# A change to a kernel

A Trainium2 kernel in raw Bass. Each change is traced through the code before it is run; then its result is given, and at the end why.

## The inputs

From the reference program:

~~~python
D_MODEL = 1024
BATCH = 1
SEQ = 512
DEPTH = 2
N_MIXERS = 2
N_A_LAYERS = (DEPTH + 1) // 2
N_B_LAYERS = DEPTH // 2
EPS = 1e-6
HG_HEADS = 6
HG_KDIM = 128
HG_VDIM = 128
HG_CHUNK = 64
HG_F = HG_HEADS * HG_KDIM
HG_V = HG_HEADS * HG_VDIM
MLA_HEADS = 6
MLA_Q_LORA = 384
MLA_KV_LORA = 256
MLA_NOPE = 128
MLA_ROPE = 64
MLA_QK = MLA_NOPE + MLA_ROPE
MLA_VDIM = 128
ROPE_THETA = 10000.0
Q_BLOCK = 128
MEM_LEN = 256
MEM_HEADS = 4
MEM_HDIM = 64
MEM_W = MEM_HEADS * MEM_HDIM
MIX_W = 768
OUT_W = MIX_W + MEM_W
HG_IN_W = 2 * HG_F + 2 * HG_V + MEM_W
MLA_IN_W = MLA_Q_LORA + MLA_KV_LORA + MLA_ROPE + MEM_W
D_FF = 2816
CONV_W = 3
DEPTH_2 = 1
CTX_LEN = 256
GRID_W = 64
W_CONV = 512
W_FNO = 512
N_FGROUPS = 4
N_HEADS = 8
HEAD_DIM = 64
W_ATTN = N_HEADS * HEAD_DIM
WIN_H = 8
WIN_W = 16
Q_BLOCK_W = 16
K_BLOCK_W = 2 * WIN_W
N_BRANCH = 3
NEG_INF = -1e30
D_IN = 4 * W_CONV + 2 * W_FNO + 4 * W_ATTN + N_BRANCH * D_MODEL
KV_LO = 4 * W_CONV + 2 * W_FNO + W_ATTN
def setup_inputs(seed=0):
    out = dict(first_inputs(seed))
    for name, value in second_inputs(seed + 1).items():
        if name != "x":
            out[name + "_2"] = value
    return out
def setup_inputs(seed=0):
    import zlib
    import numpy as np
    out = dict(_drawn_inputs(seed))
    spreads = {}
    factors = {'mix_norm_g': 3.416,
     'ffn_norm_g': 2.847,
     'mem_norm_g': 8.0,
     'mem_q_norm_g': 8.0,
     'mem_k_norm_g': 8.0,
     'conv_b': 2.941,
     'hg_lb_logits': 2.729,
     'hg_out_norm_g': 4.768,
     'mla_qa_norm_g': 8.0,
     'mla_kva_norm_g': 8.0,
     'mla_q_norm_g': 8.0,
     'mla_k_norm_g': 8.0,
     'ctx_2': 8.0,
     'c_ctx_2': 3.944,
     'norm_g_2': 5.454,
     'b_ada_2': 8.0,
     'b_in_2': 8.0,
     'b_conv_2': 64.0,
     'rpb_2': 200.0,
     'w_br_c_2': 2.769}
    for name, (base, spread) in spreads.items():
        noise = np.random.default_rng([zlib.crc32(name.encode()), seed]).standard_normal(out[name].shape)
        drawn = base * np.exp(spread * noise) if base else spread * noise
        out[name] = __import__('jax').numpy.asarray(drawn.astype(out[name].dtype))
    for name, factor in factors.items():
        out[name] = (out[name] * factor).astype(out[name].dtype)
    return out
~~~

## The kernel

This version passes the check below. Parts that the changes do not touch are left out, as marked.

~~~python
from contextlib import ExitStack
import numpy as np
import concourse.bass as bass
from concourse import mybir
from concourse.alu_op_type import AluOpType as ALU
F32, F32R, U32, I32 = mybir.dt.float32, mybir.dt.float32r, mybir.dt.uint32, mybir.dt.int32
ACT = mybir.ActivationFunctionType
AX = mybir.AxisListType.X
P, T, D, KC = 128, 512, 1024, 8
NMEM = 256
FF = 2816
FC = FF // P
# ... lines 13 to 19 left out
S_M = S_Z0 + 6
S_Z0B = S_M + 4
S_O0 = S_Z0B + 7
S_U0 = S_O0 + 4
# ... lines 24 to 71 left out
def build(nc, dr, out):
# ... lines 73 to 75 left out
    def at(name, off, shape, dt=F32):
        return nc.alloc_sbuf_tensor_at(name, shape, dt, offset=off)
# ... lines 78 to 158 left out
    ps = nc.alloc_psum_tensor("ps", [P, 8, T], F32)
# ... lines 160 to 170 left out
    with ExitStack() as ctx:
# ... lines 172 to 174 left out
        hi_ready, lo_ready = sem("hi_ready"), sem("lo_ready")
        used = sem("used")
        emptied = sem("emptied")
# ... lines 178 to 243 left out
        def _(sp):
# ... lines 245 to 247 left out
            def load(s, src):
                if s >= 2:
                    sp.wait_ge(lo_ready, s - 1)
                wd = src.shape[1]
                sp.dma_start(wraw[:, s % 2, 0:wd], src).then_inc(raw_ready[s % 2], 16)
            def load_many(s0, n, dram):
# ... lines 254 to 258 left out
                with sp.Fori(0, (n - i0) // 2) as i:
                    for u in range(2):
                        s = s0 + i0 + u
                        src = dram[bass.ds(2 * i + (i0 + u), 1), :, :].rearrange("a p n -> (a p) n")
                        sp.wait_ge(lo_ready, 2 * i + (s - 1))
# ... lines 264 to 270 left out
            with sp.Fori(0, (S_O0 - 3) // 2) as i:
                for u in range(2):
                    src = dr["w0"][bass.ds(2 * i + (2 + u), 1), :, :].rearrange("a p n -> (a p) n")
                    sp.wait_ge(lo_ready, 2 * i + (1 + u))
                    sp.dma_start(wraw[:, u, :], src).then_inc(raw_ready[u], 16)
            load(S_O0 - 1, dr["w0"][S_O0 - 1])
            for s0, dram in ((S_O0, "w0b"), (S_D0, "wd0"), (S_Z1, "w1"), (S_D1, "wd1"), (S_QKV, "w2")):
# ... lines 278 to 284 left out
        def _(pe):
            mm = nc.tensor.matmul
            def three(o, wsl, asl, K, moving_w=False):
                for k in range(K):
                    for n, (a, b) in enumerate(((0, 0), (0, 1), (1, 0))):
                        l, r = (wsl(a, k), asl(b, k)) if not moving_w else (asl(b, k), wsl(a, k))
                        last = mm(o, l, r, start=(k == 0 and n == 0), stop=(k == K - 1 and n == 2))
                return last
            def wv(par, cols, width=256, off=0, n=P):
                return lambda a, k: (whi, wlo)[a][:, par, k * cols + off:k * cols + off + n]
            def hv_(k0=0):
                return lambda a, k: (hh, hl)[a][:, k0 + k, :]
            def first_slot(S, q, ready=split_done, xh=hh, xl=hl):
                pe.wait_ge(lo_ready, S + 1)
                for k in range(8):
                    pe.wait_ge(ready, q + k + 1)
                    for b in range(2):
                        o, w_ = ps[:, 2 * (S % 2) + b, :], wv(S % 2, 256, off=b * P)
# ... lines 303 to 305 left out
                last.then_inc(used, 1)
# ... lines 307 to 310 left out
            def slot_loop(S, n, body, lead=1, q=None, early=False, raw=None):
# ... lines 312 to 314 left out
                if raw is not None:
                    raw_slot(S, *raw)
                    pe.wait_ge(emptied, S)
                    pe.wait_ge(lo_ready, S + 2)
                    body((S + 1) % 2).then_inc(used, 1)
                    i0 = 2
                elif q is not None:
                    first_slot(S, q)
                    if not i0:
                        pe.wait_ge(lo_ready, S + 2)
                        body((S + 1) % 2).then_inc(used, 1)
                        i0 = 2
                elif i0:
                    pe.wait_ge(lo_ready, S + 1)
                    body(S % 2).then_inc(used, 1)
# ... lines 330 to 332 left out
                if m == 1:
                    for u in range(2):
                        s = S + i0 + u
                        pe.wait_ge(emptied, max(s - lead, S - 1 if early else S))
                        pe.wait_ge(lo_ready, s + 1)
                        body(s % 2).then_inc(used, 1)
                    return
                with pe.Fori(0, m) as i:
                    for u in range(2):
                        s = S + i0 + u
                        pe.wait_ge(emptied, 2 * i + (s - lead))
                        pe.wait_ge(lo_ready, 2 * i + (s + 1))
                        body(s % 2).then_inc(used, 1)
            def plain(par, act=None, K=8):
                a = act or hv_()
                for b in range(2):
                    last = three(ps[:, 2 * par + b, :], wv(par, 256, off=b * P), a, K)
# ... lines 350 to 373 left out
            def out_slots(S, q, early=False, xh=hh, xl=hl):
# ... lines 375 to 380 left out
                pe.wait_ge(emptied, s - 1)
                pe.wait_ge(lo_ready, s + 1)
                for b in range(2):
                    three(ps[:, 2 * (s % 2) + b, :], wv(s % 2, 256, off=b * P),
                          lambda a, k: (xh, xl)[a][:, k, :], 8).then_inc((half_used, used)[b], 1)
            def mid_slot(s):
                if s > 1:
                    pe.wait_ge(emptied, s - 1)
                pe.wait_ge(lo_ready, s + 1)
                plain(s % 2).then_inc(used, 1)
            first_slot(S_Z0, 0, nx_lo)
            norm_sum(0)
            pe.wait_ge(m_in, 16)
            for n in range(4):
                pe.wait_ge(ev, 8 + n - 1)
                for j in range(4):
                    k, mt = 2 * n + j // 2, j % 2
                    last = nc.tensor.transpose(ps[:, 4 + n % 2, j * P:(j + 1) * P], mtok[:, mt, k * P:(k + 1) * P], cc("ident"))
                last.then_inc(tr, 1)
            pe.wait_ge(ada_cs, 1)
            for a in range(2):
                ada_slot(a)
            mid_slot(1)
            pe.wait_ge(msq_added, 8)
            mm(ps[:, 4, 0:NMEM], cc("ones"), msq[:, 2, :], start=True, stop=True).then_inc(sum_ready, 1)
            for a in range(2, 4):
                ada_slot(a)
            mid_slot(2)
            for a in range(4, 7):
                ada_slot(a)
            mid_slot(3)
            for a in range(7, 10):
                ada_slot(a)
            mid_slot(4)
            for a in range(10, 12):
                ada_slot(a)
            mid_slot(5)
            for tt in range(4):
                nc.tensor.transpose(ps[:, 5, 48 + tt:49 + tt], rstdn[0:1, tt * P:(tt + 1) * P], cc("ident")[0:1, 0:1])
            pe.wait_ge(ada_row, 6)
            for n in range(24):
                last = mm(ps[:, 5, 2 * n:2 * n + 2], arow[:, n // 2, n % 2 * P:n % 2 * P + P], cc("sel"), start=True, stop=True)
            last.then_inc(ada_t, 1)
            def mem_proj(l):
                def act(a, k):
                    return (mh, ml)[a][l][:, k, :]
                s = S_M + 2 * l
                pe.wait_ge(split_done, Q_MEM + 8 * l + 8)
                pe.wait_ge(emptied, s - 1)
                pe.wait_ge(lo_ready, s + 1)
                for b in range(2):
                    last = three(ps[:, 2 * (s % 2), b * NMEM:(b + 1) * NMEM], wv(s % 2, 256, off=b * P), act, 8)
                last.then_inc(used, 1)
                s += 1
                pe.wait_ge(emptied, s - 1)
                pe.wait_ge(lo_ready, s + 1)
                for mt in range(2):
                    last = three(ps[:, 2 * (s % 2), mt * NMEM:(mt + 1) * NMEM], wv(s % 2, 256, n=256),
                                 lambda a, k: act(a, k)[:, mt * P:(mt + 1) * P], 8, moving_w=True)
                last.then_inc(used, 1)
            mem_proj(0)
            mem_proj(1)
            pe.wait_ge(mod_ready, 1)
            def hn_sums(r, mats):
                if r >= 2:
                    pe.wait_ge(hn_rstd, r - 1)
                for j, m in enumerate(mats):
                    i = HN_AT[r] + j
                    pe.wait_ge(hn_sq, i + 1)
                    lhs, rhs = m(i)
                    mm(ps[:, 4 + r % 2, :], lhs, rhs, start=(j == 0), stop=(j == len(mats) - 1)).then_inc(hn_mm, 1)
            def whole(name):
                return lambda i: (cc(name), sqbuf(i))
            for l in range(2):
                hn_sums(H_KM + l, [whole("b64")])
            def tok_major(par):
                for tt in range(4):
                    last = three(ps[:, 2 * par + tt // 2, (tt % 2) * 256:(tt % 2) * 256 + 256], wv(par, 256, n=256),
                                 lambda a, k: (hh, hl)[a][:, k, tt * P:(tt + 1) * P], 8, moving_w=True)
                return last
# ... lines 461 to 466 stand in the diff
                        pe.wait_ge(lv_q, 2 * k + hf - 1)
                        pe.wait_ge(lv_cp, 2 * k + hf - 1)
                    if k >= 2:
                        pe.wait_ge(lv_k, 2 * k + hf - 3)
                    for h in range(3 * hf, 3 * hf + 3):
                        for c in range(4):
# ... lines 473 to 485 stand in the diff
                if n >= 2:
                    pe.wait_ge(st_tc, n - 1)
# ... lines 488 to 493 stand in the diff
                    pe.wait_ge(st_s, n - 1)
                for c in range(3):
                    last = mm(ps[:, 2 + n % 2, c * P:(c + 1) * P], hkT[:, n, c, :], hv[:, c, n * P:(n + 1) * P],
                              start=True, stop=True)
                last.then_inc(st_kv, 1)
            for h in range(HH):
                if h == 0:
                    pe.wait_ge(st_tc, HH)
                pe.wait_ge(st_s, h + 1)
                if h >= 2:
                    pe.wait_ge(ho_cp, h - 1)
                for c in range(4):
                    t = slice(c * P, (c + 1) * P)
                    last = mm(ps[:, h % 2, t], hv[:, c, h * P:(h + 1) * P], hA[:, h, t], start=True, stop=(c == 0))
                    if c:
                        last = mm(ps[:, h % 2, t], hS[:, c - 1, h, :], hq[:, h, t], start=False, stop=True)
                last.then_inc(ho_mm, 1)
                if h >= 1:
                    hn_sums(H_HG + h - 1, [whole("ones")])
            hn_sums(H_HG + 5, [whole("ones")])
            for j in range(2):
                hn_sums(H_QM0 + j, [whole("b64")])
            def attention(kind, U0, G0, scores, pv, ready=None):
                us = units(kind)
                for n in range(len(us) + 3):
                    if n < len(us):
                        u = U0 + n
                        if n == 0 and ready:
                            ready()
                        if u >= 3:
                            pe.wait_ge(ex_ready, u - 2)
                        scores(n, 4 + u % 3).then_inc(sc_ready, 1)
                    if 2 <= n < len(us) + 2:
                        u = U0 + n - 2
                        pe.wait_ge(pn_ready, u + 1)
                        if u >= 2:
                            pe.wait_ge(pt_ready, u - 1)
                        b = (7, 3)[u % 2]
                        for j in range(us[n - 2][0]):
                            last = nc.tensor.transpose(ps[:, b, j * P:(j + 1) * P], prs[kind][:, u % 3, j * P:(j + 1) * P], cc("ident"))
                        last.then_inc(tp_ready, 1)
                    if n >= 3 and us[n - 3][2]:
                        g = G0 + us[n - 3][1]
                        pe.wait_ge(pt_ready, U0 + n - 2)
                        if g >= 2:
                            pe.wait_ge(*OREAD[g - 2])
                        pv(us[n - 3][1], g % 2).then_inc(pv_done, 1)
            OREAD = [(t_ready, q + 1) for q in (*range(Q_Y0 + 6, Q_Y0 + 8), *range(Q_Y1, Q_Y1 + 8))]
            prs = {"mem": pr0, "mla": pr1}
            def mem_attention(l, q, kmm, vmm):
                def scores(n, b):
                    h, tt = n // 4, n % 4
                    r = slice(64 * (h % 2), 64 * (h % 2) + 64)
                    return mm(ps[:, b, 0:NMEM], q[r, h // 2, tt * P:(tt + 1) * P], kmm[r, h // 2, :], start=True, stop=True)
                def pv(g, b):
                    for h in (2 * g, 2 * g + 1):
                        for c in range(2):
                            last = mm(ps[64 * (h % 2):64 * (h % 2) + 64, b, :], vmm[:, c, h * 64:(h + 1) * 64],
                                      pts[l][h % 2][:, c, :], start=(c == 0), stop=(c == 1))
                    return last
                prs["mem"] = (pr0, pr1)[l]
                r = (H_QM0, H_QM1)[l]
                attention("mem", (A_M0, A_M1)[l], (G_M0, G_M1)[l], scores, pv, lambda: pe.wait_ge(hn_done, r + 2))
            pts = [pt0, pt1]
            mem_attention(0, qm0, km0, vm0)
            out_slots(S_O0, Q_Y0, xh=oh0, xl=ol0)
            def ffn(S_U, S_D, layer):
                slot_loop(S_U, 22, plain, raw=(2 * layer + 1, 2 * layer + 1, S_U - 1))
                pe.wait_ge(f_lo, 22 * layer + 11)
                with pe.Fori(0, 4) as i:
                    for n in range(2):
                        s = S_D + 2 * n
                        pe.wait_ge(emptied, 4 * i + (s - 2))
                        for hf in range(2):
                            pe.wait_ge(lo_ready, 4 * i + (s + hf + 1))
                            if n == 0 and hf == 1:
                                pe.wait_ge(f_lo, 22 * layer + 22)
                            par = (s + hf) % 2
                            for k in range(11):
                                for m, (a, b) in enumerate(((0, 0), (0, 1), (1, 0))):
# ... lines 574 to 576 left out
                            last.then_inc(used, 1)
# ... lines 578 to 582 left out
            def uq(par):
                for b in range(3):
                    last = three(ps[:, uq_bank(par, b), :], wv(par, 384, off=b * P), hv_(), 3)
# ... lines 586 to 588 left out
            def ukv(par):
                b0 = ukv_bank(par)
                for b in range(2):
                    three(ps[:, b0 + b, :], wv(par, 512, off=b * P), hv_(3), 2)
                for tt in range(4):
                    last = three(ps[:, b0 + 2 + tt // 2, (tt % 2) * 256:(tt % 2) * 256 + 256], wv(par, 512, off=256, n=256),
# ... lines 595 to 656 left out
            pe.wait_ge(lo_ready, S_QKV + 3)
            pe.wait_ge(emptied, S_QKV + 1)
            plain(S_QKV % 2).then_inc(used, 1)
            pe.wait_ge(msq_added, 16)
            mm(ps[:, 6, 0:NMEM], cc("ones"), csq[:, 2, :], start=True, stop=True).then_inc(sum_ready, 1)
            def kv_ctx(par):
                pe.wait_ge(split_done, Q_CTX + 8)
                for b in range(2):
                    last = three(ps[:, 4 + par, b * NMEM:(b + 1) * NMEM], wv(par, 256, off=b * P),
                                 lambda a, k: (ch, cl)[a][:, k, :], 8)
                return last
            for s in (S_QKV + 3, S_QKV + 4):
                pe.wait_ge(emptied, s - 1)
                pe.wait_ge(lo_ready, s + 1)
                plain(s % 2)
                kv_ctx(s % 2).then_inc(used, 1)
            for u in range(2):
                s = S_QKV + 5 + u
                pe.wait_ge(emptied, s - 1)
                pe.wait_ge(lo_ready, s + 1)
                kv_ctx(s % 2).then_inc(ctx_used, 1)
                plain(s % 2).then_inc(used, 1)
# ... lines 679 to 710 left out
            for n in range(17):
# ... lines 712 to 724 left out
                if n < 16:
                    s, m = W_FILL + n // 4, n // 2
                    if n % 4 == 0:
                        pe.wait_ge(lo_ready, s + 1)
                    if n % 4 == 2 or n == 0:
                        pe.wait_ge(emptied, s)
                    wt = wv(s % 2, 256, off=m % 2 * P)
# ... lines 732 to 735 left out
                    if n % 4 == 3:
                        last.then_inc(used, 1)
# ... lines 738 to 743 left out
            pe.wait_ge(lo_ready, S_GC + 4)
            pe.wait_ge(emptied, S_GC + 3)
            plain((S_GC + 3) % 2).then_inc(used, 1)
            def branch(S, q, xh, xl):
                pe.wait_ge(split_done, q + 4)
                for s in (S, S + 1):
                    pe.wait_ge(emptied, S)
                    pe.wait_ge(lo_ready, s + 1)
                    for b in range(4):
                        last = three(ps[:, 4 * (s - S) + b, :], wv(s % 2, 512, off=b * P),
                                     lambda a, k: (xh, xl)[a][:, k, :], 4)
                    last.then_inc(used, 1)
# ... lines 756 to 792 left out
        def _(pool):
            def lo(s, i=None, wd=SLOT):
                n = s + 1 if i is None else 2 * i + (s + 1)
                pool.wait_ge(hi_ready, n)
                nc.gpsimd.tensor_tensor(wlo[:, s % 2, 0:wd], wraw[:, s % 2, 0:wd], whi[:, s % 2, 0:wd].bitcast(F32),
                                        ALU.subtract).then_inc(lo_ready, 1)
# ... lines 799 to 809 left out
            for s in range(S_Z0B, S_Z0B + 5):
                lo(s)
            for k in range(1, 8):
# ... lines 813 to 823 left out
                if k in (1, 3, 5):
                    lo(S_Z0B + 5 + k // 2)
            lo_many(S_O0 + 1, S_D0 - S_O0 - 1)
# ... lines 827 to 831 left out
            def bias(p):
                cb, hp = p // 4, p % 4
                off = (0, -8, -8, -16)[cb] + 16
                for e in range(2):
# ... lines 836 to 838 left out
                    nc.gpsimd.tensor_tensor(wbm[:, u % 4, :].rearrange("p (r c) -> p r c", c=32), wbias[:, :, 2 * hp + e, off:off + 32],
# ... lines 840 to 851 left out
        def _(act):
# ... lines 853 to 861 left out
            def conv(s, i=None, step=2):
                k = 0 if i is None else i
                h = step // 2
                if s >= 2 or i is not None:
                    act.wait_ge(used, k * step + (s - 1))
# ... lines 867 to 869 left out
            def conv_upto(n):
                while state["conv"] <= min(n, NS - 1):
                    conv(state["conv"])
                    state["conv"] += 1
# ... lines 874 to 884 left out
                    if i >= 2:
                        act.wait_ge(sq_added, i - 1)
                    A(tb[k % 2], xT[:, k, :], ACT.Square).then_inc(sq_ready, 1)
            def rnorm(i, src, dst, scale, eps):
                act.wait_ge(sum_ready, i + 1)
                link(A(dst, src, ACT.Ln, bias=eps, scale=scale))
                A(dst, dst, ACT.Exp, scale=-0.5).then_inc(rstd_ready, 1)
            act.wait_ge(v_in, 16)
            act.wait_ge(cs_zero, 1)
            A(cspad[:, :, 0:2], vv("cc", 0, 16).rearrange("p (k c) -> p k c", c=2), ACT.Silu).then_inc(ada_cs, 1)
            nc.scalar.preload_act_table_set("natural_log_exp_and_others")
            act.wait_ge(c_in, 16)
            def x_chunk(k):
                act.wait_ge(ev, k + 1)
                hi_x("mix0", k)
            squares(0, x_chunk, range(4))
            conv_upto(0)
            act.dma_start(con[:, NC0:NC], dr["con"][:, NC0:NC]).then_inc(k_in, 16)
            act.dma_start(mtok[:], dr["mem"].rearrange("a (t p) d -> p (a t) d", p=P)).then_inc(m_in, 16)
            for a in range(3):
                load_ada(a)
            squares(0, x_chunk, range(4, 8))
            act.wait_ge(k_in, 16)
            conv_upto(1)
            rnorm(0, ps[:, 7, :], rstdn[:], 1.0 / D, cc("e1"))
            conv_upto(2)
            for n in range(8):
                act.wait_ge(ev, 8 + n // 2 + 1)
                if n >= 2:
                    act.wait_ge(msq_added, n - 1)
                A(msq[:, n % 2, :], memT[:, n, :], ACT.Square).then_inc(msq_ready, 1)
            load_ada(3)
            load_ada(4)
            conv_upto(3)
            rnorm(1, ps[:, 4, 0:NMEM], msq[:, 2, :], 1.0 / D, cc("e1"))
            load_ada(5)
            load_ada(6)
            conv_upto(4)
            for a in range(7, 10):
                load_ada(a)
            conv_upto(5)
            load_ada(10)
            load_ada(11)
            for l in range(2):
                conv_upto(5 + l)
                for k in range(8):
                    hi(mh[l][:, k, :], wd=NMEM)
            conv_upto(7)
            def hn_sq_(r, tiles):
                for j, (wait, x) in enumerate(tiles):
                    i = HN_AT[r] + j
                    if wait:
                        wait()
                    if i >= 2:
                        act.wait_ge(hn_mm, i - 1)
                    A(sqbuf(i), x, ACT.Square).then_inc(hn_sq, 1)
            def hn_ln(r, scale, eps):
                act.wait_ge(hn_mm, HN_AT[r + 1])
                if r >= 2:
                    act.wait_ge(hn_done, r - 1)
                link(A(rst(r), ps[:, 4 + r % 2, :], ACT.Ln, bias=eps, scale=scale))
                A(rst(r), rst(r), ACT.Exp, scale=-0.5).then_inc(hn_rstd, 1)
            def hn_pipe(items):
                for n in range(len(items) + 1):
                    if n < len(items):
                        items[n][1]()
                    if n:
                        r, _, scale, eps, then = items[n - 1]
                        hn_ln(r, scale, eps)
                        if then:
                            then()
            for l in range(2):
                conv_upto(S_M + 2 * l + 2)
                hn_sq_(H_KM + l, [(lambda: act.wait_ge(emptied, S_M + 2 * l + 1), (km0, km1)[l][:].rearrange("p a b -> p (a b)"))])
                conv_upto(S_M + 2 * l + 3)
            for l in range(2):
                hn_ln(H_KM + l, 1.0 / 64, cc("e1"))
            act.wait_ge(g_dve, 1)
            A(lbx[:, 0:18], lbx[:, 0:18], ACT.Exp).then_inc(g_act, 1)
            A(hk[:], hk[:], ACT.Sigmoid).then_inc(g_act, 1)
            A(hq[:], hq[:], ACT.Silu).then_inc(g_act, 1)
            for s in range(S_Z0B + 2, S_O0 + 1):
                conv_upto(s)
            conv_upto(S_O0 + 1)
            for n in range(HH):
                act.wait_ge(st_tr, n + 1)
                A(hkT[:, n, 0:3, :], ps[:, n % 2, 0:3 * P].rearrange("p (c k) -> p c k", k=P), ACT.Copy).then_inc(st_tc, 1)
            act.wait_ge(emptied, S_O0)
            A(hgate[:], hgate[:], ACT.Silu).then_inc(g_act, 1)
            nc.scalar.preload_act_table_set("natural_log_exp_and_others")
            hn_pipe([(H_HG + h, lambda h=h: hn_sq_(H_HG + h, [(lambda: act.wait_ge(ho_cp, h + 1), hA[:, h, :])]), 1.0 / P, cc("e1"),
                      (lambda h=h: hi(oh0[:, h - 1, :])) if h else None) for h in range(HH)] +
                    [(H_QM0 + j, lambda j=j: hn_sq_(H_QM0 + j, [(None, qm0[:, j, :])]), 1.0, cc("e64"),
                      None if j else lambda: hi(oh0[:, 5, :])) for j in range(2)])
            def attention(kind, U0, G0, prb, evac, pvbuf, xh, chunk):
                us = units(kind)
                for n in range(len(us) + 4):
                    if n < len(us):
                        u = U0 + n
                        wd = us[n][0] * P
                        act.wait_ge(mx_ready, u + 1)
                        if u >= 3:
                            act.wait_ge(tp_ready, u - 2)
                        A(prb[:, u % 3, 0:wd], ps[:, 4 + u % 3, 0:wd], ACT.Exp, bias=nmx[:, u % 4:u % 4 + 1],
                          accum_out=sm[:, u % 4:u % 4 + 1]).then_inc(ex_ready, 1)
                    if 2 <= n < len(us) + 2:
                        m = n - 2
                        u = U0 + m
                        act.wait_ge(tp_ready, u + 1)
                        w_ = pvbuf(m)
                        if w_:
                            act.wait_ge(pv_done, w_)
                        dst, src = evac(m, ps[:, (7, 3)[u % 2], :])
                        A(dst, src, ACT.Copy).then_inc(pt_ready, 1)
                    if n >= 4 and us[n - 4][2]:
                        hi(xh[:, chunk + us[n - 4][1], :])
            def mem_att(l):
                def evac(m, b):
                    h, tt = m // 4, m % 4
                    return (pt0, pt1)[l][h % 2][:, 0:2, tt * P:(tt + 1) * P], b[:, 0:256].rearrange("p (c t) -> p c t", t=P)
                G = (G_M0, G_M1)[l]
                attention("mem", (A_M0, A_M1)[l], G, (pr0, pr1)[l], evac, lambda m: G + 1 if m >= 8 else G, (oh0, oh1)[l], 6)
            mem_att(0)
            def out_proj(S, n, g=None):
                conv_upto(S + 1)
                conv_upto(S + 2)
                for j in range(4):
                    conv_upto(S + j + 1)
                    for k in (2 * j, 2 * j + 1):
                        i = 8 * n + k
                        if k == 6:
                            act.wait_ge(half_taken, n // 2 + 1)
                        else:
                            act.wait_ge(emptied, S + j + 1)
                        if g:
                            hi_x(g, k)
                        act.wait_ge(sq_added, i - 1)
                        A(tb[k % 2], xT[:, k, :], ACT.Square).then_inc(sq_ready, 1)
                state["conv"] += S + 5 < NS
            out_proj(S_O0, 1, "ffn0")
            nc.scalar.preload_act_table_set("natural_log_exp_and_others")
            rnorm(2, ps[:, 7, :], rstdn[:], 1.0 / D, cc("e1"))
            def ffn_up(S, layer):
                cw, cb = VOFF[f"cw{layer}"], VOFF[f"cb{layer}"]
                b0 = 22 * layer
                conv_upto(S + 1)
                act.wait_ge(hi_ready, S + 2)
                with act.Fori(0, 11) as i:
                    for u in range(2):
                        s = S + u
                        par = s % 2
                        conv(s + 2, i)
                        act.wait_ge(f_lo, 2 * i + b0)
                        for ab in range(2):
                            act.wait_ge(f_sc, 4 * i + (2 * b0 + 2 * u + ab + 1))
                            col = cb + 22 * ab + u
                            wc = cw + 88 + 22 * ab + u
                            A(scr[:, 2 * u + ab, :], ps[:, 2 * par + ab, :], ACT.Identity, bias=vec[:, bass.ds(2 * i + col, 1)],
                              scale=vec[:, bass.ds(2 * i + wc, 1)]).then_inc(f_acc, 1)
                        act.wait_ge(f_conv, 2 * i + (b0 + u + 1))
                        A(scr[:, 2 * u, :], scr[:, 2 * u, :], ACT.Silu).then_inc(f_silu, 1)
                        act.wait_ge(f_g, 2 * i + (b0 + u + 1))
                        A(gh[:].rearrange("p c t -> p (c t)")[:, bass.ds((2 * i + u) * T, T)], scr[:, 2 * u, :],
                          ACT.Copy).then_inc(f_hi, 1)
                state["conv"] = S + 24
            def ffn_down(S, n, g=None):
                for k in range(8):
                    for j in (1, 2):
                        conv_upto(S + 2 * k + j)
                    act.wait_ge(emptied, S + 2 * k + 2)
# ... lines 1055 to 1062 left out
            act.wait_ge(used, S_Z1)
# ... lines 1064 to 1116 left out
            act.wait_ge(used, S_QKV)
# ... lines 1118 to 1190 left out
            act.wait_ge(used, S_A)
# ... lines 1192 to 1226 left out
        def _(dve):
# ... lines 1228 to 1278 left out
            def empty(s):
                dve.wait_ge(used, s + 1)
# ... lines 1281 to 1289 left out
            def take_z0(s):
                j = s - S_Z0 if s < S_M else s - S_Z0B + 6
                empty(s)
                if 6 <= j < 9:
                    for q in range(2):
                        for a in range(2):
                            last = TS(hv[:, 2 * q + a, (j - 6) * 256:(j - 5) * 256], bank(s, q)[:, 256 * a:256 * a + 256],
                                      rtok[:, 2 * q + a:2 * q + a + 1], None, ALU.mult)
                else:
                    dst, n = (hq, 0) if j < 3 else (hk, 6) if j < 6 else (qm0, 18) if j < 10 else (hgate, 20)
                    for b in range(2):
                        last = TT(dst[:, 2 * j + b - n, :], bank(s, b) if j < 6 else ps[:, 6 + b, :], rstdn[:], ALU.mult)
                last.then_inc(emptied, 1)
# ... lines 1303 to 1307 left out
                V.tensor_copy(memT[:, 2 * n:2 * n + 2, :].rearrange("p a b -> p (a b)"), ps[:, 4 + n % 2, :]).then_inc(ev, 1)
            dve.wait_ge(rstd_ready, 1)
            take_z0(0)
            ada_rows(0)
            for k in range(8):
                add_msq(msq, 0, k)
            take_z0(1)
            ada_rows(1)
            take_z0(2)
            ada_rows(2)
            take_z0(3)
            ada_rows(3)
            ada_rows(4)
            take_z0(4)
            ada_rows(5)
            dve.wait_ge(rstd_ready, 2)
            for l in range(2):
                for k in range(8):
                    split(lambda t: STT(out=t, in0=memT[:, k, :], scalar=vv(f"mem{l}", k), in1=msq[:, 2, :],
                                        op0=ALU.mult, op1=ALU.mult), mh[l][:, k, :], ml[l][:, k, :], wd=NMEM)
                flush()
                if l == 0:
                    take_z0(5)
            dve.wait_ge(ada_t, 1)
            link(V.tensor_copy(rtok, ps[:, 5, 48:52]))
            link(TT(mod.rearrange("p (n c) -> p n c", c=2), ps[:, 5, 0:48].rearrange("p (n c) -> p n c", c=2),
                    vv("bada", 0, 24).unsqueeze(2).to_broadcast([P, 24, 2]), ALU.add))
            TS(gsc, mod[:, 16:32], 1.0, None, ALU.add).then_inc(mod_ready, 1)
            dve.wait_ge(mod_ready, 1)
            link(TT(gsc.rearrange("p (n c) -> p n c", c=2), gsc.rearrange("p (n c) -> p n c", c=2),
                    vv("ng2", 0, 8).unsqueeze(2).to_broadcast([P, 8, 2]), ALU.mult))
            for l in range(2):
                s = S_M + 2 * l
                empty(s)
                V.tensor_copy((km0, km1)[l][:].rearrange("p a b -> p (a b)"), bank(s, 0)).then_inc(emptied, 1)
                empty(s + 1)
                V.tensor_copy((vm0, vm1)[l][:].rearrange("p a b -> p (a b)"), bank(s + 1, 0)).then_inc(emptied, 1)
            for l in range(2):
                kk = (km0, km1)[l][:].rearrange("p a b -> p (a b)")
                hn_apply(H_KM + l, [(kk, kk, vv(f"mk{l}"))])
            l3 = vv("lb", 0, 18).rearrange("p (r h) -> p r h", h=HH)
            mxl, e3, sl = lbx[:, 18:24], lbx[:, 0:18].rearrange("p (r h) -> p r h", h=HH), lbt
            link(TT(mxl, l3[:, 0, :], l3[:, 1, :], ALU.max))
            link(TT(mxl, mxl, l3[:, 2, :], ALU.max))
            TT(e3, l3, mxl.unsqueeze(1).to_broadcast([P, 3, HH]), ALU.subtract).then_inc(g_dve, 1)
            take_z0(S_Z0B)
            dve.wait_ge(g_act, 1)
            link(TT(sl, e3[:, 0, :], e3[:, 1, :], ALU.add))
            link(TT(sl, sl, e3[:, 2, :], ALU.add))
            link(V.reciprocal(sl, sl))
            link(TT(lbt, e3[:, 0, :], sl, ALU.mult))
            link(TS(oml, lbt, -1.0, 1.0, ALU.mult, ALU.add))
            dve.wait_ge(g_act, 2)
            for h in range(HH):
                last = TS(hb[:, h, :], hk[:, h, :], oml[:, h:h + 1], lbt[:, h:h + 1], ALU.mult, ALU.add)
            last.then_inc(g_dve, 1)
            dve.wait_ge(g_dve, 2)
            TS(hk[:], hb[:], -1.0, 1.0, ALU.mult, ALU.add).then_inc(g_dve, 1)
            take_z0(S_Z0B + 1)
            take_z0(S_Z0B + 2)
            SC = float(P) ** -0.5
            dve.wait_ge(g_act, 3)
            for k in range(8):
                for hf in range(2):
                    dve.wait_ge(lv_mm, 2 * k + hf + 1)
                    if k == 0:
                        for h in range(3 * hf, 3 * hf + 3):
                            last = STT(out=hA[:, h, :].rearrange("p (c t) -> p c t", t=P), in0=ps[:, h, :].rearrange("p (c t) -> p c t", t=P),
                                       scalar=SC, in1=cc("ident").unsqueeze(1).to_broadcast([P, 4, P]), op0=ALU.mult, op1=ALU.mult)
                        last.then_inc(lv_cp, 1)
                        q = hq[:, 3 * hf:3 * hf + 3, :]
                        STT(out=q, in0=q, scalar=SC, in1=hb[:, 3 * hf:3 * hf + 3, :], op0=ALU.mult, op1=ALU.mult).then_inc(lv_q, 1)
                        continue
                    h = 1 << k - 1
                    if k > 1:
                        dve.wait_ge(lv_t, 2 * k + hf - 3)
                    right = pairs(hq, hf, h)[:, :, h:2 * h]
                    TT(right, right, spread(pairs(hb, hf, h)[:, :, h - 1:h], h), ALU.mult).then_inc(lv_q, 1)
                    n, l = 64 // h, 7 - k
                    msk = cc("lvl", 64 * l, 64).bitcast(U32).rearrange("p (g t) -> p g t", t=h)
# ... lines 1388 to 1396 stand in the diff
                for c in range(3):
                    kvp = ps[:, 2 + n % 2, c * P:(c + 1) * P]
                    if c == 0:
                        ins = copy(hS[:, 0, n, :], kvp)
                    else:
                        ins = STT(out=hS[:, c, n, :], in0=hS[:, c - 1, n, :], scalar=chunk_decay[:, n * 4 + c:n * 4 + c + 1], in1=kvp,
                                  op0=ALU.mult, op1=ALU.add)
                    if c < 2:
                        link(ins)
                ins.then_inc(st_s, 1)
            dve.wait_ge(g_act, 4)
            def gated(h):
                split(lambda t: TT(t, hA[:, h, :], hgate[:, h, :], ALU.mult), oh0[:, h, :], ol0[:, h, :])
            for h in range(HH):
                dve.wait_ge(ho_mm, h + 1)
                V.tensor_copy(hA[:, h, :], ps[:, h % 2, :]).then_inc(ho_cp, 1)
                if h >= 1:
                    hn_apply(H_HG + h - 1, [(hA[:, h - 1, :], hA[:, h - 1, :], vv("hgo"))])
                    dve.wait_ge(hn_done, H_HG + h)
                    gated(h - 1)
            hn_apply(H_HG + 5, [(hA[:, 5, :], hA[:, 5, :], vv("hgo"))])
            dve.wait_ge(hn_done, H_HG + 6)
            gated(5)
            flush()
            for j in range(2):
                hn_apply(H_QM0 + j, [(qm0[:, j, :], qm0[:, j, :], vv("mq0"))])
            def attention(kind, U0, G0, prb, consume):
                us = units(kind)
                for n in range(len(us) + 4):
                    if n < len(us):
                        u = U0 + n
                        wd = us[n][0] * P
                        dve.wait_ge(sc_ready, u + 1)
                        V.tensor_reduce(nmx[:, u % 4:u % 4 + 1], ps[:, 4 + u % 3, 0:wd], AX, ALU.max,
                                        negate=True).then_inc(mx_ready, 1)
                    if 1 <= n < len(us) + 1:
                        u = U0 + n - 1
                        wd = us[n - 1][0] * P
                        dve.wait_ge(ex_ready, u + 1)
                        link(V.reciprocal(rc[:, u % 4:u % 4 + 1], sm[:, u % 4:u % 4 + 1]))
                        x = prb[:, u % 3, 0:wd]
                        TS(x, x, rc[:, u % 4:u % 4 + 1], None, ALU.mult).then_inc(pn_ready, 1)
                    if n >= 4 and us[n - 4][2]:
                        g = us[n - 4][1]
                        dve.wait_ge(pv_done, G0 + g + 1)
                        consume(g, (G0 + g) % 2)
            def take(c, xh, xl):
                def f(g, b):
                    split(lambda t: copy(t, ps[:, b, :]), xh[:, c + g, :], xl[:, c + g, :])
                return f
            attention("mem", A_M0, G_M0, pr0, take(6, oh0, ol0))
            flush()
            def round_slot(s):
                dve.wait_ge(used, s - 1)
                dve.wait_ge(sq_ready, sq_count[s])
                dve.wait_ge(raw_ready[s % 2], 16 * (s // 2 + 1))
                V.tensor_copy(whi[:, s % 2, :], wraw[:, s % 2, :]).then_inc(hi_ready, 1)
            sq_count = {S_O0 + 5: 16, S_D0 + 17: 24, S_O1 + 5: 32, S_D1 + 17: 40}
            def out_proj(S, n, gate=None, nx=None, g=None):
                def use(k):
                    if g:
                        lo_x(nx, g, k)
                    add_sq(n, k)
                def update(s, k):
                    x = xT[:, k, :]
                    if gate is None:
                        return TT(x, x, bank(s, k % 2), ALU.add)
                    return STT(out=x, in0=bank(s, k % 2), scalar=gate(k), in1=x, op0=ALU.mult, op1=ALU.add)
                for j in range(3):
                    empty(S + j)
                    update(S + j, 2 * j)
                    update(S + j, 2 * j + 1).then_inc(emptied, 1)
                    for k in (2 * j - 2, 2 * j - 1):
                        if k >= 0:
                            use(k)
                for k in (4, 5):
                    use(k)
                dve.wait_ge(half_used, n // 2 + 1)
                update(S + 3, 6).then_inc(half_taken, 1)
                use(6)
# ... lines 1477 to 1481 left out
            out_proj(S_O0, 1, nx=1, g="ffn0")
            def ffn_up(S, layer):
# ... lines 1484 to 1486 left out
                with dve.Fori(0, 11) as i:
                    for u in range(2):
# ... lines 1489 to 1493 left out
                        dve.wait_ge(used, 2 * i + (s + 1))
# ... lines 1495 to 1893 left out
~~~

## The check

Each version is built for the chip and then run in the instruction-level simulator with its race detector on. The run must end, and the outputs must be finite and agree with the reference within bounds. A version can fail by a data race, a semaphore race, a deadlock, NaN or inf, wrong values, a read of memory that it has not written, or a refusal by the build. The simulator fills memory that was never written with NaN and refuses most reads of bytes that still belong to an earlier tile.

## Change 1, to the kernel above

~~~diff
--- before.py
+++ after.py
@@ -461,6 +461,14 @@
             slot_loop(S_Z0B, 3, tok_major)
             pe.wait_ge(g_dve, 3)
             pe.wait_ge(emptied, S_Z0B + 3)
+            def gate_half(k):
+                s, b = S_Z0B + 3 + k // 2, k % 2
+                if b == 0:
+                    pe.wait_ge(emptied, s)
+                    pe.wait_ge(lo_ready, s + 1)
+                last = three(ps[:, 6 + b, :], wv(s % 2, 256, off=b * P), hv_(), 8)
+                if b:
+                    last.then_inc(used, 1)
             for k in range(8):
                 for hf in range(2):
                     if k:
@@ -473,13 +481,8 @@
                             t = slice(c * P, (c + 1) * P)
                             last = mm(ps[:, h, t], hk[:, h, t], hq[:, h, t], start=True, stop=True)
                     last.then_inc(lv_mm, 1)
-                s, b = S_Z0B + 3 + k // 2, k % 2
-                if b == 0:
-                    pe.wait_ge(emptied, s)
-                    pe.wait_ge(lo_ready, s + 1)
-                last = three(ps[:, 6 + b, :], wv(s % 2, 256, off=b * P), hv_(), 8)
-                if b:
-                    last.then_inc(used, 1)
+                if k < 6:
+                    gate_half(k)
             pe.wait_ge(lv_cp, 16)
             for n in range(HH):
                 pe.wait_ge(lv_k, 13 + n // 3)
@@ -488,6 +491,9 @@
                 for c in range(3):
                     last = nc.tensor.transpose(ps[:, n % 2, c * P:(c + 1) * P], hk[:, n, c * P:(c + 1) * P], cc("ident"))
                 last.then_inc(st_tr, 1)
+                if n == 1:
+                    gate_half(6)
+            gate_half(7)
             for n in range(HH):
                 pe.wait_ge(st_tc, n + 1)
                 if n >= 2:
@@ -1388,9 +1394,10 @@
                     src = ps[:, 3 * hf:3 * hf + 3, :].rearrange("p a t -> p (a t)").rearrange("p (c g t) -> p c g t", c=12, t=2 * h)[:, :, :, h:2 * h]
                     dst = hA[:, 3 * hf:3 * hf + 3, :].rearrange("p a t -> p (a t)").rearrange("p (c g t) -> p c g t", c=12, t=2 * h)[:, :, :, h:2 * h]
                     V.copy_predicated(dst, msk.unsqueeze(1).to_broadcast([P, 12, n, h]), src).then_inc(lv_cp, 1)
-                if k % 2:
+                if k in (1, 3, 5):
                     take_z0(S_Z0B + 3 + k // 2)
             dve.wait_ge(lv_t, 14)
+            take_z0(S_O0 - 1)
             link(V.tensor_copy(chunk_decay.rearrange("p (h c) -> p h c", c=4), hb[:].rearrange("p h (c t) -> p h c t", t=P)[:, :, :, P - 1]))
             for n in range(HH):
                 dve.wait_ge(st_kv, n + 1)
~~~

### Trace

1. The diff in order.
- PE hunk 1: the gate projection moves into `gate_half(k)`: slots `S_Z0B + 3 + k // 2`, banks 6 and 7, semaphores `emptied`, `lo_ready`, `used`.
- PE hunk 2: the level loop calls it for k = 0..5 only.
- PE hunk 3: `gate_half(6)` follows transpose group n = 1, and `gate_half(7)` follows all six groups (banks 0/1, `st_tr`, `st_tc`).
- DVE hunk: `take_z0` stays after k = 1, 3, 5. The fourth one becomes `take_z0(S_O0 - 1)`, after `dve.wait_ge(lv_t, 14)` and before `chunk_decay`.

2. Slot numbers. `mid_slot(1)` follows `first_slot(S_Z0, 0, nx_lo)`, so S_Z0 = 0. Then S_M = 6, S_Z0B = 10, S_O0 = 17. `gate_half(0..7)` covers slots 13, 13, 14, 14, 15, 15, 16, 16. `empty(s)` waits `used >= s + 1`, so slot 16 is reported by `used` = 17, which only `gate_half(7)` raises.

3. First and middle trips. At k = 0, PE waits `emptied >= 13`, `lo_ready >= 14`, and computes bank 6. At k = 1 it computes bank 7 and raises `used` to 14. At k = 5, `used` reaches 16 and DVE's `take_z0(15)` raises `emptied` to 16. These trips are as before.

4. Can `gate_half(6)` overwrite banks 6/7 while DVE still reads slot 15? It waits `emptied >= 16`, and `take_z0(15)` attaches that increment to its last read; the bank 6 read precedes it on the FIFO Vector queue. `lo_ready >= 17` comes from the Pool's `lo(S_Z0B + 5 + k // 2)` at k = 3, slot 16. That needs `hi_ready` 17, and `conv(16)` needs `used >= 15`, met after k = 3. This access is ordered.

5. Does DVE take the right slot and columns? `take_z0(16)` gives j = 12, dst = `hgate`, indices 24 + b - 20 = 4 and 5, read from banks 6 and 7. These are the same bytes as the former k = 7 take. `empty(16)` guards both banks. DVE has by then raised `lv_cp` to 16, so PE's `pe.wait_ge(lv_cp, 16)` does not depend on this take.

6. Who else consumed `used` = 17? The removed k = 7 block supplied it before `pe.wait_ge(lv_cp, 16)`. ACT executes `for s in range(S_Z0B + 2, S_O0 + 1): conv_upto(s)`, finishing at slot 17, then `conv_upto(S_O0 + 1)`, which is `conv(18)`. With `i` None, k = 0 and the printed wait is `act.wait_ge(used, k * step + (s - 1))`, so `used >= 17`. This protects the weight buffer of parity 0, still held by slot 16.

7. Does ACT reach its `hkT` copies without that value? Their loop, `act.wait_ge(st_tr, n + 1)` then `A(hkT...).then_inc(st_tc, 1)`, stands after `conv_upto(S_O0 + 1)` in ACT's program. The Trainium skill gives ScalarE a strict FIFO queue, so the copies cannot pass the blocked conversion. `st_tc` remains 0 until `used` is 17.

8. PE through the transpose loop. With n = 0, `lv_k >= 13`, transposes to bank 0, `st_tr` = 1. With n = 1, bank 1, `st_tr` = 2, then `gate_half(6)`: b = 0, so no `used` increment and `used` stays 16. With n = 2, PE executes `pe.wait_ge(st_tc, n - 1)`, that is `st_tc >= 1`. Could another engine supply it? The printed increment for these transposes is ACT's copy, and the buffer protocol (bank n % 2 freed by the copy) matches it exactly. PE therefore stops at n = 2, before `gate_half(7)`.

9. The cycle: PE waits for `st_tc` 1; ACT waits at `conv(18)` for `used` 17; `used` 17 lies in `gate_half(7)`, behind groups n = 2..5 on PE. In the former order, slot 16 finished in the level loop, so `conv(18)` could clear before n = 2. DVE also sits in `take_z0(16)` for `used >= 17`, and SP's later loads cannot raise either semaphore.

10. Does any earlier fault come first? Accesses up to n = 1 use banks 0/1 after `lv_cp` 16 and banks 6/7 after `emptied` 16; both are ordered, and shapes are unchanged. No read precedes its write. The cycle is independent of timing, being made of fixed program order and threshold waits. The forecast is a deadlock among PE, ACT and DVE at the third transpose group.

Verdict before the run: it deadlocks (chance of passing: 3 in 100).

### Result

The version deadlocked.

~~~text
DeadlockException: Deadlock detected!
simulate(): machine quiescent with 15 timeline(s) still parked — deadlock:
  Core 0: PE waits for ACT, ACT waits for PE.
  The program has branches, so an instruction said to be still to come may never run.
  Core 0: PE is stuck at I-1776 (Matmult, kernel.py:492): st_tc (Sem150) is 0 and must be >= 1. ACT I-7075 (Activation, kernel.py:977) would add 1, but comes 2 instructions after I-7072, where ACT is stuck; 5 more instructions would add to it.
  Core 0: ACT is stuck at I-7072 (EventSemaphore, just before kernel.py:875): used (Sem104) is 16 and must be >= 17. PE I-1817 (Matmult, kernel.py:291) would add 1, but comes 38 instructions after I-1776, where PE is stuck; 66 more instructions would a
~~~

## Trying a fix

Step 9's cycle: PE's third transpose group needs `st_tc` 1; ACT's `conv(18)` needs `used` 17 but sees 16. `gate_half(7)` must precede that group. Placing it after n = 1 also keeps slot 16's matmuls before the `hkT` writes, whatever left-out allocations share.

~~~diff
--- before.py
+++ after.py
@@ -494,5 +494,5 @@
                 if n == 1:
                     gate_half(6)
-            gate_half(7)
+                    gate_half(7)
             for n in range(HH):
                 pe.wait_ge(st_tc, n + 1)
~~~

`gate_half(7)` has b = 1, so it waits on nothing and raises `used` to 17 before PE asks for `st_tc`. That frees `conv(18)`, then the copies, and also `take_z0(16)`. Both halves stay outside the level loop, and banks 0/1 and 6/7 stay disjoint. The count of increments is unchanged. What remains is a wait in a left-out line, such as the `lv_t` or `lv_k` producers, which the first failure did not implicate. Chance of passing: 93 in 100.

The patched version passed the check.

The passing run confirms that raising `used` to 17 before the third group breaks the cycle; the patched version was not run on a chip. The patch cures the fault but gives up `gate_half(7)` after groups n = 2..5. "`gate_half(7)` must precede that group" holds only while `conv_upto(S_O0 + 1)` stands ahead of the copies. The printed wait of each copy is for `st_tr`, so moving that conversion behind the six copies would also break this cycle. Sharing by `hkT` is a guess at left-out lines; the run does not settle it.

## Why change 1 failed

The deciding rule comes from the code: two in-order programs must not each hold, behind a wait, the increment that the other waits for. Before the change, slot 16's increment came in the level loop, ahead of every transpose group, so the conversion of slot 18 could clear. A chip would hang as well, since the Trainium skill's page "Debugging Trainium Hangs" counts unsatisfiable semaphore waits as a cause; not run.

The trace in hindsight. The forecast was right, and by the true cause. Steps 6 to 9 decided it, and they hold. The recounted numbers hold too: slots 13 to 16, `used` 16 after `gate_half(5)`, j = 12, `hgate` indices 4 and 5, `lv_cp` 16. Step 9's claim that DVE "also sits in" `take_z0(16)` rests on left-out lines, since the increments of `lv_t` are not printed; the cycle does not need it. Step 10 goes too far in naming DVE as a party to the deadlock: the message's cycle is between PE and ACT alone, and neither semaphore in it is waiting for DVE. The failing run did not settle the bank 6/7 ordering of steps 4 and 5. The patched version ran through both gate halves and the take of slot 16 with no race reported, which agrees with those steps.

To carry over. When an increment is moved behind other waits of its own engine, check every engine that waits for the count it raises. None of them may hold, behind that wait in its own program order, an increment that the passed waits need, directly or through another engine.
